# A change to a kernel

A Trainium2 kernel in raw Bass. Each change is traced through the code before it is run; then its result is given, and at the end why.

## The inputs

From the reference program:

~~~python
D_MODEL = 1024
BATCH = 1
SEQ = 256
DEPTH = 1
EPS = 1e-6
GRID_W = 64
D_MIX = D_MODEL
GLA_HEADS = 4
GLA_DK = 64
GLA_DV = 128
GLA_KEY_WIDTH = GLA_HEADS * GLA_DK
GLA_WIDTH = GLA_HEADS * GLA_DV
GLA_GATE_RANK = 16
GLA_GATE_NORM = 16.0
GLA_CHUNK = 64
ATT_HEADS = 8
ATT_KV_HEADS = 2
ATT_HEAD_DIM = 64
ATT_WIDTH = ATT_HEADS * ATT_HEAD_DIM
ATT_KV_WIDTH = ATT_KV_HEADS * ATT_HEAD_DIM
Q_BLOCK = 128
ROPE_THETA = 10000.0
N_GROUPS = 8
EXPERTS_PER_GROUP = 8
N_EXPERTS = N_GROUPS * EXPERTS_PER_GROUP
TOP_K = 2
D_EXPERT = 512
MOE_BLOCK = 128
IN_SIZES = (GLA_KEY_WIDTH, GLA_KEY_WIDTH, GLA_WIDTH, GLA_WIDTH,
            GLA_GATE_RANK, GLA_GATE_RANK,
            ATT_WIDTH, ATT_KV_WIDTH, ATT_KV_WIDTH)
D_IN = 2336
N_MEM = 256
NORM_EPS = 1e-6
NEG_INF = -1e30
MIX_WIDTH = D_MODEL
MOBA_WIDTH = MIX_WIDTH // 2
RET_WIDTH = MIX_WIDTH - MOBA_WIDTH
MOBA_HEAD_DIM = 64
MOBA_HEADS = MOBA_WIDTH // MOBA_HEAD_DIM
MOBA_BLOCK = 256
MOBA_TOPK = 3
MOBA_Q_BLOCK = 32
def setup_inputs(seed=0):
    out = dict(first_inputs(seed))
    for name, value in second_inputs(seed + 1).items():
        if name != "x":
            out[name + "_2"] = value
    return out
def setup_inputs(seed=0):
    import zlib
    import numpy as np
    out = dict(_drawn_inputs(seed))
    spreads = {}
    factors = {'gla_up_fwd_bias': 2.936,
     'gla_out_gain': 3.78,
     'q_norm_gain': 2.859,
     'k_norm_gain': 2.768,
     'b_group': 4.863,
     'b_expert': 5.897,
     'att_out_gain': 4.025,
     'norm2_gain': 2.816}
    for name, (base, spread) in spreads.items():
        noise = np.random.default_rng([zlib.crc32(name.encode()), seed]).standard_normal(out[name].shape)
        drawn = base * np.exp(spread * noise) if base else spread * noise
        out[name] = __import__('jax').numpy.asarray(drawn.astype(out[name].dtype))
    for name, factor in factors.items():
        out[name] = (out[name] * factor).astype(out[name].dtype)
    return out
~~~

## The kernel

This version passes the check below. Parts that the changes do not touch are left out, as marked.

~~~python
from contextlib import ExitStack
import numpy as np
import concourse.bass as bass
from concourse import mybir
F32 = mybir.dt.float32
I32 = mybir.dt.int32
ALU = mybir.AluOpType
ACT = mybir.ActivationFunctionType
AX = mybir.AxisListType
P = 128
SEQ, D = 256, 1024
TT = SEQ // P
# ... lines 13 to 15 left out
GATE_NORM = 16.0
GQA_H, GQA_KV, HD = 8, 2, 64
NG, EPG, NE, F_EXP = 8, 8, 64, 512
# ... lines 19 to 38 left out
RING, SLOT = 6, 4096
TOK = 32
BATCH = 4
# ... lines 42 to 47 left out
PRE_UNITS = 8
FAR = 4096.0
GQA_PAIRS = [(0, 2), (1, 3), (4, 6), (5, 7)]
MOE_UNITS = [(part, q) for q in range(BATCH) for part in ("gate", "up", "down")]
assert len(MOE_UNITS) == 2 * RING
def shape_constants():
# ... lines 54 to 57 left out
    half = GLA_CHUNK // 2
# ... lines 59 to 62 left out
    cols = {
# ... lines 64 to 68 left out
        "slot": np.tile(np.arange(TOK), (P, 1)),
# ... lines 70 to 84 left out
    at, n = {}, 0
    for name, a in cols.items():
        at[name] = (n, n + a.shape[1])
# ... lines 88 to 111 left out
def build(nc, t_in, consts, out):
    c1_at, c2_at = consts["c1_at"], consts["c2_at"]
    with ExitStack() as ctx:
# ... lines 115 to 121 stand in the diff
                ("n", "mix mix2 pc pf"),
                ("tp", "n1 mm mix n2 pm mix2 pc pf"),
                ("Ta", "n1 mm mix n2 pm mix2 pc cmix pf"),
                ("Tv", "n1 mm mix n2 pm mix2 pc cmix pf")):
# ... lines 126 to 141 left out
        for signal in ("sc", "nm", "exp", "scaled", "ptp", "PT", "pv"):
            for stage, base in (("gqa", 0), ("moba", 8), ("cross", 14)):
                counted[f"{stage}_{signal}"] = ("attention_" + signal, base, 1)
        for signal, name in (("gs_mm", "sc"), ("gs_tp", "ptp"), ("gs_act", "exp"), ("gs_dve", "PT")):
            counted[signal] = ("attention_" + name, 22, 1)
        for signal, base in (("gu_mm", 0), ("down_mm", 2 * GU_FIRST), ("down_fin", 2 * GU_FIRST + 4)):
            counted[signal] = ("ffn_mm", base, 1)
# ... lines 149 to 154 stand in the diff
        SUM_AT["co"] = SUM_AT["cq"] + 5
        counted["in2_T"], counted["down_T"] = ("down_T", 0, 1), ("down_T", SUM_AT["co"] + 5, 1)
# ... lines 157 to 180 left out
        def S(name):
            name = counted.get(name, (name,))[0]
            if name not in sems:
                sems[name] = ctx.enter_context(nc.semaphore(name))
            return sems[name]
        def at(name, value):
            _, base, stride = counted.get(name, (name, 0, 1))
            return S(name), base + stride * value
        ring = sb("ring", RING * SLOT)
        x = sb("x", TT * D).rearrange("p (t d) -> p t d", t=TT)
        xn = sb("xn", TT * D).rearrange("p (t d) -> p t d", t=TT)
        xT_ = sb("xT", KD * SEQ)
        xT = xT_.rearrange("p (k s) -> p k s", k=KD)
        mix_ = sb("mix", TT * D)
        mix = mix_.rearrange("p (t d) -> p t d", t=TT)
# ... lines 196 to 201 left out
        col_gain = sb("col_gain", 7 * KD).rearrange("p (r k) -> p r k", r=7)
# ... lines 203 to 206 left out
        def C1(name, lo=0, hi=None):
            a, b = c1_at[name]
            return c1[:, a + lo:(b if hi is None else a + hi)]
        def C2(name, lo=0, hi=None):
            a, b = c2_at[name]
            return c2[:, a + lo:(b if hi is None else a + hi)]
        ident = C1("ident")
        bank = [ctx.enter_context(nc.psum_tensor(f"bank{i}", [P, 512], F32)) for i in range(8)]
# ... lines 215 to 217 left out
        def slot(g):
            return ring[:, (g % RING) * SLOT:(g % RING + 1) * SLOT]
# ... lines 220 to 263 left out
        r8 = [temp(16).rearrange("p (t e) -> p t e", t=TT) for _ in range(6)]
        rg = [temp(16).rearrange("p (t e) -> p t e", t=TT) for _ in range(4)]
        rs = [temp(TT) for _ in range(12)]
# ... lines 267 to 395 left out
        def post_slot(u):
            return slot(POST_SLOTS[u % POST_RING])
        def post_wait(eng, u):
            eng.wait_ge(*at(f"w2_in{u % POST_RING}", 32 * (u // POST_RING + 1)))
# ... lines 400 to 413 stand in the diff
                sp.wait_ge(*at(*slot_read[g - RING]))
                u = OUT_G.index(g)
                sp.dma_start(slot(g).rearrange("p (k c) -> p k c", k=KD), chunks(t_in["w_out"][0])[:, :, 512 * u:512 * (u + 1)]
                             ).then_inc(S(f"w1_in{g % RING}"), 16)
            def moe_load(u, expert):
# ... lines 419 to 424 stand in the diff
                sp.dma_start(dst[:, :, 0:h], w[:, :, 0:h]).then_inc(S(f"moe_in{RING - 1}"), 16)
                sp.dma_start(dst[:, :, h:], w[:, :, h:]).then_inc(S("moe_half"), 16)
            def moe_slot_free(u, done):
                part, q = MOE_UNITS[u - RING]
                n = done + q + 1 if u >= RING else done - BATCH + q + 1
                sp.wait_ge(*at({"gate": "moe_g", "up": "moe_gu", "down": "moe_d"}[part], n))
            def experts_of(b, u):
                return bass.ds(b * BATCH + MOE_UNITS[u][1], 1)
            rows = chunks(t_in["w_ckv_2"][0])
# ... lines 434 to 439 stand in the diff
                else:
                    sp.wait_ge(*at(*slot_read[PRE_UNITS + u - RING]))
                moe_load(u, bass.ds(MOE_UNITS[u][1], 1))
                if u == 1:
                    sp.wait_ge(*at("mm_tp", TT))
                    resident(row_gain[:, 0, :], 6, 1, 0, "ckw_in")
                    sp.wait_ge(*at("rest_mm", 2))
                    sp.wait_ge(*at("gqa_qk", 1))
                    resident(c1[:, dead:dead + D], 7, 1, 0, "ckw_in")
                if PRE_UNITS + u - RING == SCRATCH:
                    sp.wait_ge(*at("mix_n", TT))
                    resident(aux[:, 0:4 * D], 0, 4, D, "cvw_in")
# ... lines 452 to 461 stand in the diff
                for u in range(RING, 2 * RING):
                    moe_slot_free(u, b * BATCH)
                    moe_load(u, experts_of(b, u))
                for u in range(RING):
# ... lines 466 to 473 left out
            sp.wait_ge(*at("rounds_ready", 1))
# ... lines 475 to 483 left out
            for u, (src, view, signal, value) in enumerate(post):
                if u < POST_RING:
                    part, q = MOE_UNITS[RING + (POST_SLOTS[u] - G2) % RING]
                    sp.wait_ge(S("moe_d" if part == "down" else "moe_gu"), rounds * NE + (q + 2 - BATCH))
                else:
                    sp.wait_ge(*at(post[u - POST_RING][2], post[u - POST_RING][3]))
                dst = view(post_slot(u))
                if isinstance(src, tuple):
                    for w in range(2):
                        sp.dma_start(dst[:, :, w, :], src[w]).then_inc(S(f"w2_in{u % POST_RING}"), 16)
                else:
                    h = src.shape[1] // 2
                    sp.dma_start(dst[:, 0:h, :], src[:, 0:h, :]).then_inc(S(f"w2_in{u % POST_RING}"), 16)
                    sp.dma_start(dst[:, h:, :], src[:, h:, :]).then_inc(S(f"w2_in{u % POST_RING}"), 16)
            for n, (t, lo, hi) in enumerate(((0, 0, D), (1, 0, 512), (1, 512, D))):
                sp.wait_ge(*at("ffn_x", n + 1))
                sp.dma_start(out_rows[:, t, lo:hi], x[:, t, lo:hi]).then_inc(S("stored"), 16)
            sp.wait_ge(*at("stored", 16 * 3))
        @block.gpsimd
        def _(pool):
            def load(dst, src, name):
                pool.dma_start(dst, src).then_inc(S(name), 16)
# ... lines 506 to 529 left out
                rstd_tile("n1", t, 0)
# ... lines 531 to 554 left out
                rstd_tile("n2", t, 4)
            pool.wait_ge(*at("gate_sum", 1))
            pool.tensor_tensor(r8[4], r8[1], rs[5].unsqueeze(2).to_broadcast([P, TT, EPG]), ALU.mult).then_inc(S("pool_chain"), 1)
            pool_chain[0] += 1
            pool.wait_ge(*at("pool_chain", pool_chain[0]))
            pool.tensor_tensor(gate_of.rearrange("p t (g e) -> p t g e", g=NG), rg[2].unsqueeze(3).to_broadcast([P, TT, NG, EPG]),
                               r8[4].unsqueeze(2).to_broadcast([P, TT, NG, EPG]), ALU.mult).then_inc(S("gates"), 1)
# ... lines 562 to 567 left out
                rstd_tile("pm", t, 38)
# ... lines 569 to 594 left out
        def _(pe):
            def transposes(name, src, t, b0=None):
# ... lines 597 to 599 left out
                for k in range(KD):
                    i = pe.transpose(bank[b0 + k // 4][:, (k % 4) * P:(k % 4 + 1) * P],
                                     src[:, t, k * P:(k + 1) * P], ident)
                i.then_inc(S(f"{name}_tp"), 1)
# ... lines 604 to 609 stand in the diff
            def product(name, lhsT, u, t, w, n=512, third=None, rows=None):
                for k in range(KD):
# ... lines 612 to 624 left out
            def linear_T(name, g, rhsT, j0=0, tiles=slice(0, SEQ), middle=None, free=None):
                w = post_slot(g).rearrange("p (k c) -> p k c", k=KD)
                lo, hi = tiles.start, tiles.stop
# ... lines 628 to 639 left out
            def cross_attention(lag):
# ... lines 641 to 673 left out
                for n in range(units + lag + 1):
                    if n < units:
                        scores(n)
                    if lag <= n < units + lag:
# ... lines 678 to 698 stand in the diff
                            if k == KD - 1:
                                i.then_inc(S("in_mm"), 1)
                            yield
            in_steps = in_products()
            def project(n):
# ... lines 704 to 710 stand in the diff
                if t == 0:
# ... lines 712 to 718 stand in the diff
                i = pe.transpose(bank[6][0:32, t * P:(t + 1) * P], proj[:, t, C_Z:C_Z + 32], ident)
            i.then_inc(S("zT_tp"), 1)
            pe.wait_ge(*at("colgain_in", 112))
            pe.transpose(bank[7][:, 0:7 * KD + 4], gain_rows, ident[0:7 * KD + 4, 0:7 * KD + 4]).then_inc(S("colgain_tp"), 1)
            project(6)
# ... lines 724 to 829 left out
            def out_part(u, t, part, gla_first=False):
                w = slot(OUT_G[u]).rearrange("p (k c) -> p k c", k=KD)
                pe.wait_ge(*at(f"w1_in{OUT_G[u] % RING}", 32))
                if part == "att":
                    pe.wait_ge(*at("att_o", t + 1))
                else:
                    wait_T("mix", t)
                for k in (range(4, KD) if part == "att" else range(4)):
                    a = att_oT[t][:, k - 4, :] if part == "att" else xT[:, k, t * P:(t + 1) * P]
                    i = pe.matmul(bank[product_bank("out", u, t)][:, :], a, w[:, k, :], start=(k == (0 if gla_first else 4)),
# ... lines 840 to 845 stand in the diff
                    if r == 0:
                        pe.wait_ge(*at("rest_exp", odd + 1))
# ... lines 848 to 936 left out
            def route(t, ks):
                if t == 0:
                    wait_T("n2", 0)
# ... lines 940 to 949 left out
            second_rows(0)
            out_part(1, 1, "att", True)
# ... lines 952 to 957 stand in the diff
                    i = pe.matmul(bank[2 + half][:, (k % 4) * P:(k % 4 + 1) * P], xn[:, t, k * P:(k + 1) * P], sel[:, t, :],
                                  start=(t == 0 and k % 4 == 0), stop=(t == TT - 1), skip_group_check=True)
                return i
            pe.wait_ge(*at("picked", 1))
# ... lines 962 to 968 stand in the diff
                first_gather(0, half)
# ... lines 970 to 976 stand in the diff
                first_gather(1, half).then_inc(S("moe_xg_mm"), 1)
# ... lines 978 to 986 left out
            with pe.Fori(0, rounds) as c, pe.Fori(0, NB) as b:
                it = c * NB + b
                def arrive(part, q):
                    u = MOE_UNITS.index((part, q))
                    pe.wait_ge(*at(f"moe_in{u % RING}", it * 32 + 16 * (u // RING + 1)))
# ... lines 992 to 1002 left out
                def memory_rows(q):
                    t, keys = q % 2, q // 2
                    weights, n, c = (ck_weights, CK_COLS, P + t * CK_COLS) if keys else (cv_weights, CV_COLS, t * CV_COLS)
                    if q == 0:
                        pe.wait_ge(*at("cvw_in", 48))
# ... lines 1008 to 1010 left out
                    for k in range(KD):
                        i = pe.matmul(bank[4][:, c:c + n], memT[:, k, t * P:(t + 1) * P],
# ... lines 1013 to 1018 stand in the diff
                        pe.wait_ge(*at("moe_y_a", it * (2 * BATCH) + 2 * q - 2))
                        pe.wait_ge(*at("moe_y_v", it * (2 * BATCH) + 2 * q - 2))
                    for k in range(4):
                        for m in range(4):
                            i = pe.matmul(bank[6 + q % 2][TOK * m:TOK * (m + 1), 0:SEQ],
# ... lines 1024 to 1026 left out
                def down_half(half):
                    q, w = BATCH - 1, slot(PRE_UNITS + 2 * RING - 1).rearrange("p (k c) -> p k c", k=4)
                    if half == 0:
                        arrive("down", q)
                        pe.wait_ge(*at("moe_hT", it * BATCH + q + 1))
                        pe.wait_ge(*at("moe_y_a", it * (2 * BATCH) + 2 * q - 2))
                        pe.wait_ge(*at("moe_y_v", it * (2 * BATCH) + 2 * q - 2))
                    else:
                        pe.wait_ge(*at("moe_half", it * 16 + 16))
                    for k in range(4):
                        for m in range(4):
                            c = 512 * half + P * m
                            i = pe.matmul(bank[7][TOK * m:TOK * (m + 1), P * half:P * (half + 1)],
                                          hT[:, q % 2, TOK * k:TOK * (k + 1)], w[:, k, c:c + P],
                                          start=(k == 0), stop=(k == 3), tile_position=(0, TOK * m))
                    i.then_inc(S("moe_d" if half else "moe_d0"), 1)
                def combine(t, half):
                    pe.wait_ge(*at("moe_y_a", it * (2 * BATCH) + 2 * BATCH - 1 + half))
                    pe.wait_ge(*at("moe_y_v", it * (2 * BATCH) + 2 * BATCH - 1 + half))
# ... lines 1046 to 1049 left out
                for q in range(BATCH):
# ... lines 1051 to 1068 left out
                    if q == 2:
                        memory_rows(3)
# ... lines 1071 to 1078 stand in the diff
            def unit_of(g):
                return post_slot(g).rearrange("p (k c) -> p k c", k=KD)
# ... lines 1081 to 1098 left out
            def in2_seven(u):
                (b11, b12, b21, b22), (t1, t2, t4) = in2_parts(u)
                s1, s2, s3, s4 = in2_S
                x00, x01, _, x11 = [gs_x[t][j] for t in range(TT) for j in range(2)]
# ... lines 1103 to 1300 left out
            def cq_products():
                (b11, b12, b21, b22), (t1, t2, t4) = in2_parts("cq")
                s1, s2, s3, s4 = in2_S
                x00, x01, _, x11 = [gs_x[t][j] for t in range(TT) for j in range(2)]
# ... lines 1305 to 1333 left out
            def co_products():
                (b11, b12, b21, b22), (t1, t2, t4) = in2_parts("co")
                s1, s2, s3, s4 = co_S
                x00, x01, _, x11 = [gs_x[t][j] for t in range(TT) for j in range(2)]
# ... lines 1338 to 1370 left out
            def gate_up_turn(i):
                _, quads, e11 = gate_up_buffers(i)
# ... lines 1373 to 1453 left out
        def _(act):
            A = nc.scalar.activation
            act_chain = [0]
            def link(i):
                i.then_inc(S("act_chain"), 1)
                act_chain[0] += 1
                act.wait_ge(*at("act_chain", act_chain[0]))
# ... lines 1461 to 1464 left out
            def square(name, src, col, junk, t):
                A(junk[:, t, :], src[:, t, :], ACT.Square, accum_out=stat[:, col + t:col + t + 1]
                  ).then_inc(S(f"{name}_ss"), 1)
            def evac_T(name, gain=None, dst=xT, tiles=range(TT), b0=(4, 6)):
                for t in tiles:
# ... lines 1470 to 1473 left out
                    else:
                        for k in range(4):
                            i = A(dst[:, k, t * P:(t + 1) * P], src[:, k * P:(k + 1) * P], ACT.Copy,
                                  scale=col_gain[:, gain, k:k + 1])
# ... lines 1478 to 1483 left out
            for r, name in enumerate(("g_pre_mix_2", "g_mem_2", "g_pre_cross_2", "g_pre_ffn_2",
                                      "norm2_gain", "final_gain")):
                act.dma_start(gain_rows[KD * (r + 1):KD * (r + 2), :], (t_in[name] if name == "final_gain" else t_in[name][0]).rearrange("(k p) -> k p", p=P)
                              ).then_inc(S("colgain_in"), 16)
            act.dma_start(gain_rows[7 * KD:7 * KD + 4, :], t_in["att_out_gain"][0].rearrange("(k p) -> k p", p=P)
                          ).then_inc(S("colgain_in"), 16)
            act.wait_ge(*at("colgain", 1))
# ... lines 1491 to 1498 stand in the diff
            act.wait_ge(*at("n1_rstd", 1))
            def in_evac(u):
                c, n = IN_UNITS[u]
                act.wait_ge(*at("in_mm", 2 * u + 1))
                A(proj[:, 0, c:c + n], bank[0][:, 0:n], ACT.Copy, scale=stat[:, 0:1]).then_inc(S("in_ev0"), 1)
# ... lines 1504 to 1522 left out
            for di in range(2):
                for ch in range(2):
# ... lines 1525 to 1530 left out
                    A(key_exp[:, i4, :, :].rearrange("p i t c -> p (i t) c")[:, :, o:o + GLA_CHUNK], b[:, :, 0, :], ACT.Exp,
                      scale=-1.0 / GATE_NORM).then_inc(S("sum_exp"), 1)
            for di in range(2):
                act.wait_ge(*at("rest_mm", di + 1))
                A(key_rest[:, di, :, :].rearrange("p t c -> p (t c)"), bank[6 + di][:, :], ACT.Exp,
                  scale=1.0 / GATE_NORM).then_inc(S("rest_exp"), 1)
# ... lines 1537 to 1540 left out
            for r in range(2):
                A(gqa_qT[:, 2 * r:2 * r + 2, :].rearrange("p r s -> p (r s)"), bank[2 + r][:, :], ACT.Copy,
                  scale=HD ** -0.5).then_inc(S("gqa_T"), 1)
# ... lines 1544 to 1552 left out
            def gla_copies(t):
                act.wait_ge(*at("gla_o", t + 1))
                for odd in range(2):
                    src = bank[6 + odd][:, 0:2 * P].rearrange("p (r d) -> p r d", r=2)
                    for dst, f, name in ((o_gla[:, t, :], ACT.Copy, "gla_oc"), (gate_tmp[:, 1, t, :], ACT.Square, "gla_sq")):
                        A(dst.rearrange("p (r o d) -> p r o d", r=2, o=2)[:, :, odd, :], src, f).then_inc(S(name), 1)
# ... lines 1559 to 1583 left out
            def second_evac(half):
                act.wait_ge(*at("n2_tp", 2 + half))
                for k in range(4):
                    i = A(xT[:, 4 * half + k, P:2 * P], bank[6 + half][:, k * P:(k + 1) * P], ACT.Copy,
                          scale=col_gain[:, 5, 4 * half + k:4 * half + k + 1])
                i.then_inc(S("n2_Ta"), 1)
            for t in range(TT):
# ... lines 1591 to 1597 stand in the diff
                    second_evac(1)
                act.wait_ge(*at("n2_rstd", t + 1))
                A(xn[:, t, :].rearrange("p (k q) -> p q k", k=KD), x[:, t, :].rearrange("p (q k) -> p q k", k=KD), ACT.Copy,
                  scale=stat[:, 4 + t:5 + t]).then_inc(S("n2_n"), 1)
            act.wait_ge(*at("route_d", 1))
            A(rg[1], rg[0], ACT.Exp).then_inc(S("route_e"), 1)
            act.wait_ge(*at("route_d", 2))
            A(r8[4], r8[2], ACT.Exp).then_inc(S("route_e"), 1)
# ... lines 1606 to 1617 left out
            with act.Fori(0, rounds) as c, act.Fori(0, NB) as b:
                it = c * NB + b
                def last_rows(half):
                    act.wait_ge(*at("moe_d" if half else "moe_d0", (it * BATCH + BATCH) if half else it + 1))
                    for m in (0, 2):
                        c0 = 512 * half + P * m
                        i = A(y_batch[TOK * (BATCH - 1):TOK * BATCH, c0:c0 + P],
                              bank[7][TOK * m:TOK * (m + 1), P * half:P * (half + 1)], ACT.Copy)
                    i.then_inc(S("moe_y_a"), 1)
                act.wait_ge(*at("moe_selT_tp", it + 1))
                A(sel_gateT, bank[5][:, 0:SEQ], ACT.Copy).then_inc(S("moe_selT"), 1)
                for q in range(BATCH):
                    rows_at = bass.ds(b * CV_COLS, CV_COLS)
                    homes = [(moe_v[:, :, rows_at], kept_v), (moe_k[:, :, rows_at], kept_k)]
                    homes = [(home, kept.rearrange("p (t c) -> p t c", t=TT)) for home, kept in homes]
                    if q == 2:
                        act.wait_ge(*at("cvw_in", 48))
# ... lines 1635 to 1650 left out
                    for m in (0, 2):
                        A(y_batch[TOK * q:TOK * (q + 1), SEQ * m:SEQ * (m + 1)],
                          bank[6 + q % 2][TOK * m:TOK * (m + 1), 0:SEQ], ACT.Copy).then_inc(S("moe_y_a"), 1)
            for t in range(TT):
                act.wait_ge(*at("pm_tp", 2 * t + 1))
                for k in range(4):
                    i = A(xT[:, k, t * P:(t + 1) * P], bank[4 + 2 * t][:, k * P:(k + 1) * P], ACT.Copy,
                          scale=col_gain[:, 1, k:k + 1])
# ... lines 1659 to 1662 left out
            def evac_even(name, n, dst_of, bank_of, scale=1.0):
                for u in range(n):
                    act.wait_ge(*at(f"{name}_mm", 2 * u + 1))
                    A(dst_of(u), bank_of(u), ACT.Copy, scale=scale).then_inc(S(f"{name}_ev0"), 1)
            def two_chunks(dst, j):
                return dst[:, 2 * j:2 * j + 2, :].rearrange("p k s -> p (k s)")
            squares("pm", x, 38, mix, lambda t: act.wait_ge(*at("x_final", t + 1)))
            def in2_first(u):
# ... lines 1671 to 1674 left out
                A(proj2[:, 1, c:c + SEQ], in2_bank[u][0][:, 0:SEQ], ACT.Copy, scale=r[1]).then_inc(S("in2_ev0"), 1)
            def in2_second(u):
                c, r = IN2_UNITS[u], [in2_scale[:, t:t + 1] for t in range(TT)]
                act.wait_ge(*at("in2_mm", IN2_MM[u] + 3))
                A(proj2[:, 0, c:c + SEQ], in2_bank[u][0][:, 0:SEQ], ACT.Copy, scale=r[0]).then_inc(S("in2_ev0"), 1)
            def in2_evac(u):
# ... lines 1681 to 1683 left out
                A(proj2[:, 0, IN2_UNITS[u]:IN2_UNITS[u] + 512], bank[0][:, :], ACT.Copy, scale=in2_scale[:, 0:1]).then_inc(S("in2_ev0"), 1)
# ... lines 1685 to 1703 left out
            for r in range(2):
                act.wait_ge(*at("m_tp", r + 1))
                A(two_chunks(m_qT, r), bank[2 + r][:, :], ACT.Copy, scale=HD ** -0.5).then_inc(S("m_T"), 1)
# ... lines 1707 to 1778 left out
            A(two_chunks(c_qT, 0), bank[0][:, :], ACT.Copy, scale=CROSS_D ** -0.5).then_inc(S("cq_ev0"), 1)
# ... lines 1780 to 1827 left out
            for n, c in enumerate(LAST_PARTS):
                act.wait_ge(*at("down_ev1", n + 1))
                A(xn[:, 1, c], y[:, 1, c], ACT.Square, scale=D ** -0.5, accum_out=stat[:, 114 + n:115 + n]).then_inc(S("last_ss"), 1)
        @block.vector
        def _(dve):
            V = nc.vector
            dve_chain = [0]
            V.memset(xn[:, 0, 0:P], 0.0).then_inc(S("clock_in"), 1)
            def link(i):
                i.then_inc(S("dve_chain"), 1)
                dve_chain[0] += 1
                dve.wait_ge(*at("dve_chain", dve_chain[0]))
# ... lines 1840 to 1848 left out
            def evac_T(name, gain=None, dst=xT, tiles=range(TT), b0=(4, 6)):
                for t in tiles:
# ... lines 1851 to 1854 left out
                    else:
                        i = V.tensor_tensor(dst[:, 4:8, t * P:(t + 1) * P], src[:, :].rearrange("p (k s) -> p k s", k=4),
                                            col_gain[:, gain, 4:8].unsqueeze(2).to_broadcast([P, 4, P]), ALU.mult)
                    i.then_inc(S(f"{name}_Tv"), 1)
# ... lines 1859 to 1869 stand in the diff
                dve.wait_ge(*at("in_mm", 2 * u + 2))
                V.tensor_scalar(proj[:, 1, c:c + n], bank[1][:, 0:n], stat[:, 1:2], None, ALU.mult
# ... lines 1872 to 1876 left out
            dve.wait_ge(*at("colgain_tp", 2))
            V.tensor_copy(att_col, bank[7][:, 7 * KD:7 * KD + 4])
            link(V.tensor_copy(col_gain[:, 1:, :].rearrange("p r k -> p (r k)"), bank[7][:, KD:7 * KD]))
            V.tensor_tensor(col_gain[:, 1, :], col_gain[:, 1, :], col_gain[:, 6, :], ALU.mult).then_inc(S("colgain"), 1)
# ... lines 1881 to 1893 left out
            for t in range(TT):
                dve.wait_ge(*at("gate_ln", t + 1))
                V.scalar_tensor_tensor(la[:, t, :], bank[6 + t][:, :], 0.0, gate_tmp[:, 0, t, :], ALU.min,
                                       ALU.subtract).then_inc(S("la"), 1)
# ... lines 1898 to 1944 left out
            def gqa_max(n):
                t, h = n // 4, GQA_PAIRS[n % 4][0]
                dve.wait_ge(*at("gqa_sc", n + 1))
                V.tensor_reduce(negmax[:, 8 * t + h:8 * t + h + 3:2], bank[2 + n % 2][:, :].rearrange("p (j s) -> p j s", j=2),
                                AX.X, ALU.max, negate=True).then_inc(S("gqa_nm"), 1)
# ... lines 1950 to 2060 left out
            evac_T("n2", 5, tiles=(0,))
# ... lines 2062 to 2068 left out
            V.tensor_scalar(slots_now, C1("slot"), -float(TOK), None, ALU.add).then_inc(S("moe_round"), 1)
            add_out("out", 1, 1)
            lg, le = logits[:, :, 0:NG], logits[:, :, NG:]
            def over(v, n):
                return v.unsqueeze(2).to_broadcast([P, TT, n])
            def pick(t, between=None):
# ... lines 2075 to 2095 left out
                V.scalar_tensor_tensor(picked[:, t, :].rearrange("p (g e) -> p g e", g=NG),
                                       r8[3][:, t, :].unsqueeze(1).to_broadcast([P, NG, EPG]), 1.5,
                                       group.unsqueeze(2).to_broadcast([P, NG, EPG]), ALU.is_lt, ALU.mult).then_inc(S("picked"), 1)
# ... lines 2099 to 2110 left out
            def select(b):
                for t in range(TT):
                    i = V.tensor_tensor(sel[:, t, :].rearrange("p (q j) -> p q j", q=BATCH),
# ... lines 2114 to 2128 stand in the diff
                            moe_gain[:, 0:4].unsqueeze(2).to_broadcast([P, 4, P]), ALU.mult).then_inc(S("moe_xg_a"), 1)
            V.tensor_scalar(place[:, :, NE:], place[:, :, 0:BATCH], -float(TOK), None, ALU.add)
            dve.wait_ge(*at("route_e", 1))
            V.tensor_reduce(rs[3], rg[1], AX.X, ALU.add)
# ... lines 2133 to 2136 left out
            V.reciprocal(rs[5], rs[5]).then_inc(S("gate_sum"), 1)
            rounds = dve.value_load(rounds_i[0:1, 0:1], min_val=1, max_val=MAX_ROUNDS)
            def gathered(it):
                dve.wait_ge(*at("moe_xg_mm", it * 2 + 2))
                V.tensor_tensor(xg[:, 4:8, :], bank[3][:, :].rearrange("p (k s) -> p k s", k=4),
                                moe_gain[:, 4:8].unsqueeze(2).to_broadcast([P, 4, P]), ALU.mult).then_inc(S("moe_xg_v"), 1)
            dve.wait_ge(*at("gates", 1))
            with dve.Fori(0, rounds) as c:
                V.tensor_scalar(slots_now, slots_now, float(TOK), None, ALU.add).then_inc(S("moe_round"), 1)
                dve.wait_ge(*at("moe_round", c + 2))
                V.tensor_scalar(first_round, first_round, -1.0, 0.0, ALU.add, ALU.max)
                with dve.Fori(0, NB) as b:
# ... lines 2149 to 2159 left out
                    select(bass.ds(b * BATCH + BATCH, BATCH))
                    def last_rows(half):
                        dve.wait_ge(*at("moe_d" if half else "moe_d0", (it * BATCH + BATCH) if half else it + 1))
                        for m in (1, 3):
                            c0 = 512 * half + P * m
                            i = V.tensor_copy(y_batch[TOK * (BATCH - 1):TOK * BATCH, c0:c0 + P],
                                              bank[7][TOK * m:TOK * (m + 1), P * half:P * (half + 1)])
                        i.then_inc(S("moe_y_v"), 1)
                    def add(n):
                        half, t = n // 2, n % 2
                        xs = x[:, t, half * 512:(half + 1) * 512]
                        dve.wait_ge(*at("moe_cmb", it * 4 + n + 1))
                        V.tensor_tensor(xs, xs, bank[2 * t + half][:, :], ALU.add).then_inc(S("moe_xadd"), 1)
                    for q in range(BATCH):
# ... lines 2174 to 2186 left out
                        for m in (1, 3):
                            V.tensor_copy(y_batch[TOK * q:TOK * (q + 1), SEQ * m:SEQ * (m + 1)],
                                          bank[6 + q % 2][TOK * m:TOK * (m + 1), 0:SEQ]).then_inc(S("moe_y_v"), 1)
# ... lines 2190 to 2206 left out
            for t in range(TT):
                dve.wait_ge(*at("pm_tp", 2 * t + 2))
                V.tensor_tensor(xT[:, 4:8, t * P:(t + 1) * P], bank[5 + 2 * t][:, :].rearrange("p (k s) -> p k s", k=4),
                                col_gain[:, 1, 4:8].unsqueeze(2).to_broadcast([P, 4, P]), ALU.mult).then_inc(S("pm_Tv"), 1)
# ... lines 2211 to 2214 left out
            def in2_sums(u, *parts):
                (b11, b12, b21, b22), (t1, t2, t4) = in2_parts(u)
                for part in parts:
                    if part == "t1":
                        post_wait(dve, SEVEN_UNIT.get(u, u))
                        V.tensor_tensor(t1, b12, b11, ALU.subtract).then_inc(S("in2_T"), 1)
                    elif part == "t2":
                        dve.wait_ge(*in2_sum(u, "t1"))
                        V.tensor_tensor(t2, b22, t1, ALU.subtract).then_inc(S("in2_T"), 1)
                    elif part == "b12":
                        V.tensor_tensor(b12, b22, b12, ALU.subtract).then_inc(S("in2_T"), 1)
                    else:
                        dve.wait_ge(*in2_sum(u, "t2"))
                        V.tensor_tensor(t4, b21, t2, ALU.subtract).then_inc(S("in2_T"), 1)
# ... lines 2229 to 2270 left out
            def rope(c0, nh, hw, name, between=None):
                v = proj2[:, :, c0:c0 + nh * HD].rearrange("p t (h d) -> p t h d", d=HD)
                lo, hi = v[:, :, :, 0:hw], v[:, :, :, hw:2 * hw]
# ... lines 2274 to 2640 left out
def kernel(**inputs):
# ... lines 2642 to 2644 left out
    arrays, t_in = {}, {}
# ... lines 2646 to 2649 left out
        t_in[name] = dram(f"in_{name}_dram", np.ascontiguousarray(inputs[name]))
# ... lines 2651 to 2657 left out
~~~

## The check

Each version is built for the chip and then run in the instruction-level simulator with its race detector on. The run must end, and the outputs must be finite and agree with the reference within bounds. A version can fail by a data race, a semaphore race, a deadlock, NaN or inf, wrong values, a read of memory that it has not written, or a refusal by the build. The simulator fills memory that was never written with NaN and refuses most reads of bytes that still belong to an earlier tile.

## Change 1, to the kernel above

~~~diff
--- before.py
+++ after.py
@@ -115,7 +115,7 @@
         def sb(name, cols, dt=F32):
             return ctx.enter_context(nc.sbuf_tensor(name, [P, cols], dt))
         sems, counted = {}, {}
-        STAGE_COUNTS = {("pm", "tp"): 4, ("n2", "tp"): 3, ("n2", "Ta"): 3, ("n2", "Tv"): 1}
+        STAGE_COUNTS = {("n1", "Tv"): 3, ("pm", "tp"): 4, ("n2", "tp"): 3, ("n2", "Ta"): 3, ("n2", "Tv"): 1}
         for signal, stages in (
                 ("ss", "n1 mm att n2 fin pm om+pc oc+pf of"),
                 ("rstd", "n1 mm gqa att n2 fin pm ret om+pc oc+pf of"),
@@ -149,6 +149,7 @@
         for signal, name, base in (("w1_second", "late_in0", 0), ("w1_third", "late_in1", 0),
                                    ("w2_in3", "late_in0", 16), ("w2_in4", "late_in1", 16)):
             counted[signal] = (name, base, 1)
+        counted["moe_head"], counted["out_gla"] = ("w1_in1", 32, 1), ("colgain_tp", 2, 1)
         FIRST_QUARTERS = ("w1_first", "w1_second", "w1_third", "w1_in0")
         SUM_AT = {u: 4 * i for i, u in enumerate(IN2_SEVEN)}
         SUM_AT["cq"] = 4 * len(IN2_SEVEN)
@@ -400,14 +401,17 @@
         block = ctx.enter_context(nc.Block())
         @block.sync
         def _(sp):
-            for t in range(TT):
+            def load_x(t):
                 sp.dma_start(x[:, t, :], x_rows[:, t, :]).then_inc(S(f"x_in{t}"), 16)
+            load_x(0)
             for g, (c, n) in enumerate(IN_UNITS):
                 src = chunks(t_in["w_in"][0])[:, :, c:c + n]
                 dst = slot(g)[:, 0:KD * n].rearrange("p (k c) -> p k c", k=KD)
                 if g == 0:
                     for k, signal in enumerate(FIRST_QUARTERS):
                         sp.dma_start(dst[:, 2 * k:2 * k + 2, :], src[:, 2 * k:2 * k + 2, :]).then_inc(S(signal), 16)
+                        if k == 0:
+                            load_x(1)
                 else:
                     sp.dma_start(dst, src).then_inc(S(f"w1_in{g}"), 16)
             for g in range(RING, PRE_UNITS):
@@ -419,6 +423,13 @@
                 part, _ = MOE_UNITS[u]
                 w = t_in["w_" + part][0, expert].rearrange("e (p k) c -> p (e k c)", p=P)
                 sp.dma_start(slot(PRE_UNITS + u), w).then_inc(S(f"moe_in{u % RING}"), 16)
+            def split_load(expert):
+                w = t_in["w_down"][0, expert].rearrange("e (p k) c -> p (e k c)", p=P)
+                dst, h = slot(PRE_UNITS + RING - 1), SLOT // 2
+                sp.wait_ge(*at("out_gla", 1))
+                sp.dma_start(dst[:, 0:h], w[:, 0:h]).then_inc(S("moe_head"), 16)
+                sp.wait_ge(*at("out_mm", TT + 2))
+                sp.dma_start(dst[:, h:], w[:, h:]).then_inc(S(f"moe_in{RING - 1}"), 16)
             def last_load(expert):
                 w = t_in["w_down"][0, expert].rearrange("e (p k) c -> p (e k) c", p=P)
                 dst, h = slot(PRE_UNITS + 2 * RING - 1).rearrange("p (k c) -> p k c", k=4), D // 2
@@ -434,6 +445,9 @@
             def resident(dst, k, n, c, signal):
                 sp.dma_start(dst.rearrange("p (k c) -> p k c", k=n), rows[:, k:k + n, c:c + D]).then_inc(S(signal), 16)
             for u in range(RING):
+                if u == RING - 1:
+                    split_load(bass.ds(MOE_UNITS[u][1], 1))
+                    break
                 if PRE_UNITS + u - RING == SCRATCH:
                     sp.wait_ge(*at("gla_o", TT))
                     sp.wait_ge(*at("gqa_pv", len(GQA_PAIRS) * TT))
@@ -452,10 +466,10 @@
                     resident(aux[:, 7168:8192], 1, 1, 0, "ckw_in")
                     resident(aux[:, 4096:6144], 2, 2, 0, "ckw_in")
                     resident(ck_rows, 4, 2, 0, "ckw_in")
+                    sp.wait_ge(*at("out_mm", TT))
+                    resident(mix_[:, :], 6, 2, D, "cvw_in")
             sp.wait_ge(*at("route_mm", TT))
-            sp.wait_ge(*at("n2_n", TT))
             resident(xT_[:, :], 4, 2, D, "cvw_in")
-            resident(mix_[:, :], 6, 2, D, "cvw_in")
             sp.wait_ge(*at("picked", TT))
             resident(aux[:, 6144:7168], 0, 1, 0, "ckw_in")
             with sp.Fori(0, NB - 1) as b:
@@ -604,6 +618,9 @@
             def keep_clock(n, free):
                 for _ in range(n):
                     pe.matmul(bank[free][:, 0:P], xn[:, 0, 0:P], xn[:, 0, 0:P], start=True, stop=True)
+            def keep_warm(n, free):
+                for _ in range(n):
+                    pe.matmul(bank[free][:, 0:P], ident, ident, start=True, stop=True)
             def wait_T(name, t):
                 pe.wait_ge(*at(f"{name}_Ta", t + 1))
                 pe.wait_ge(*at(f"{name}_Tv", t + 1))
@@ -678,21 +695,24 @@
                         turn(n - lag)
                     if n > lag:
                         values(n - lag - 1)
+            FIRST_ORDER = [(0, 0), (2, 0), (0, 1), (2, 1), (4, 0), (4, 1), (6, 0), (6, 1)]
             def in_products():
                 for u, (c, n) in enumerate(IN_UNITS):
                     w = slot(u)[:, 0:KD * n].rearrange("p (k c) -> p k c", k=KD)
                     if u > 0:
                         pe.wait_ge(*at(f"w1_in{u}", 16))
-                    for lo, t in ([(2 * q, t) for q in range(4) for t in range(TT)] if u == 0 else ((0, 0), (0, 1))):
+                    for lo, t in (FIRST_ORDER if u == 0 else ((0, 0), (0, 1))):
                         if u > 0:
                             pe.wait_ge(*at(f"in_ev{t}", u))
                         else:
-                            if lo == 0 or (lo, t) == (4, 1):
-                                pe.wait_ge(*at("n1_Ta" if (lo < 4) == (t == 0) else "n1_Tv", t + 1))
                             if t == 0:
                                 pe.wait_ge(*at(FIRST_QUARTERS[lo // 2], 16))
-                            if (lo, t) == (4, 0):
-                                pe.wait_ge(*at("n1_Tv", 1))
+                                if lo < 4:
+                                    pe.wait_ge(*at("n1_Tv", 1 + lo // 2))
+                            elif lo == 0:
+                                pe.wait_ge(*at("n1_Tv", 3))
+                            if lo == 4:
+                                pe.wait_ge(*at("n1_Ta", t + 1))
                         for k in range(lo, lo + 2 if u == 0 else KD):
                             i = pe.matmul(bank[t][:, 0:n], xT[:, k, t * P:(t + 1) * P], w[:, k, :], start=(k == 0),
                                           stop=(k == KD - 1))
@@ -704,7 +724,7 @@
                 for _ in range(n):
                     next(in_steps)
             pe.wait_ge(*at("clock_in", 1))
-            keep_clock(12, 0)
+            keep_clock(8, 0)
             pe.wait_ge(*at("c1_in", 16))
             for t in range(TT):
                 pe.wait_ge(*at(f"x_in{t}", 16))
@@ -712,7 +732,7 @@
                     pe.wait_ge(*at("firstgain_in", 16))
                     pe.transpose(bank[3][:, 0:KD], gain_rows[0:KD, :], ident[0:KD, 0:KD]).then_inc(S("colgain_tp"), 1)
                 transposes("n1", x, t, 4 + 2 * t)
-            project(24)
+                project(2 if t == 0 else 22)
             for t in range(TT):
                 pe.wait_ge(*at(f"in_ev{t}", 1))
             for t in range(TT):
@@ -840,6 +860,8 @@
                                   stop=(k == (KD - 1 if gla_first else 3)))
                 if part == ("att" if gla_first else "gla"):
                     i.then_inc(S("out_mm"), 1)
+                elif gla_first:
+                    i.then_inc(S("out_gla"), 1)
             def gla_scores(r):
                 pe.wait_ge(*at("gla_qk", 3 + r))
                 for odd in range(2):
@@ -952,6 +974,7 @@
             route(0, range(KD))
             second_rows(1)
             route(1, range(0, 4))
+            keep_warm(2, 2)
             route(1, range(4, KD))
             def first_gather(t, half):
                 for k in range(4 * half, 4 * half + 4):
@@ -962,7 +985,7 @@
             pe.matmul(bank[4][:, 0:NE], C1("before"), picked[:, 0, :], start=True, stop=True).then_inc(S("place_mm"), 1)
             pe.matmul(bank[5][:, 0:NE], C1("ones"), picked[:, 0, :], start=True, stop=False)
             pe.matmul(bank[7][:, 0:NE], C1("ones"), picked[:, 0, :], start=True, stop=False)
-            keep_clock(2, 6)
+            keep_warm(4, 6)
             pe.wait_ge(*at("n2_n", 1))
             pe.wait_ge(*at("moe_sel", 0))
             for half in range(2):
@@ -970,7 +993,7 @@
             pe.wait_ge(*at("picked", 2))
             pe.matmul(bank[5][:, 0:NE], C1("before"), picked[:, 1, :], start=False, stop=True).then_inc(S("place_mm"), 1)
             pe.matmul(bank[7][:, 0:NE], C1("ones"), picked[:, 1, :], start=False, stop=True).then_inc(S("total_mm"), 1)
-            keep_clock(2, 6)
+            keep_warm(3, 6)
             pe.wait_ge(*at("n2_n", TT))
             pe.wait_ge(*at("moe_sel", 1))
             for half in range(2):
@@ -1013,6 +1036,8 @@
                                       weights[k][:, bass.ds(b * n, n)], start=(k == 0), stop=(k == KD - 1))
                 def down(q):
                     arrive("down", q)
+                    if q == 1:
+                        pe.wait_ge(*at("moe_head", 16))
                     w = slot(PRE_UNITS + MOE_UNITS.index(("down", q))).rearrange("p (k c) -> p k c", k=4)
                     pe.wait_ge(*at("moe_hT", it * BATCH + q + 1))
                     if q >= 2:
@@ -1071,8 +1096,8 @@
                     if q < BATCH - 1:
                         down(q)
                 down_half(0)
+                down_half(1)
                 combine(0, 0)
-                down_half(1)
                 combine(1, 0)
                 combine(0, 1)
                 combine(1, 1)
@@ -1491,8 +1516,8 @@
             for t in range(TT):
                 act.wait_ge(*at("n1_tp", t + 1))
                 for k in range(4):
-                    i = A(xT[:, 4 * t + k, t * P:(t + 1) * P], bank[4 + 3 * t][:, k * P:(k + 1) * P], ACT.Copy,
-                          scale=col_gain[:, 0, 4 * t + k:4 * t + k + 1])
+                    i = A(xT[:, 4 + k, t * P:(t + 1) * P], bank[5 + 2 * t][:, k * P:(k + 1) * P], ACT.Copy,
+                          scale=col_gain[:, 0, 4 + k:5 + k])
                 i.then_inc(S("n1_Ta"), 1)
             squares("n1", x, 0, mix, lambda t: act.wait_ge(*at(f"x_in{t}", 16)))
             act.dma_start(c1[:, P + 32:], consts["c1"][:, P + 32:]).then_inc(S("c1_rest"), 16)
@@ -1591,7 +1616,7 @@
                 if t == 1:
                     second_evac(0)
                 act.wait_ge(*at(f"out_ev{t}", 2))
-                square("n2", x, 4, mix, t)
+                square("n2", x, 4, xn, t)
                 if t == 0:
                     evac_T("n2", 5, tiles=(0,))
                 else:
@@ -1859,11 +1884,11 @@
             dve.wait_ge(*at("colgain_tp", 1))
             V.tensor_copy(col_gain[:, 0, :], bank[3][:, 0:KD]).then_inc(S("colgain"), 1)
             dve.wait_ge(*at("colgain", 1))
-            for t in range(TT):
-                k = slice(4 - 4 * t, 8 - 4 * t)
+            for t, lo, hi in ((0, 0, 2), (0, 2, 4), (1, 0, 4)):
                 dve.wait_ge(*at("n1_tp", t + 1))
-                V.tensor_tensor(xT[:, k, t * P:(t + 1) * P], bank[5 + t][:, :].rearrange("p (k s) -> p k s", k=4),
-                                col_gain[:, 0, k].unsqueeze(2).to_broadcast([P, 4, P]), ALU.mult).then_inc(S("n1_Tv"), 1)
+                V.tensor_tensor(xT[:, lo:hi, t * P:(t + 1) * P],
+                                bank[4 + 2 * t][:, lo * P:hi * P].rearrange("p (k s) -> p k s", k=hi - lo),
+                                col_gain[:, 0, lo:hi].unsqueeze(2).to_broadcast([P, hi - lo, P]), ALU.mult).then_inc(S("n1_Tv"), 1)
             dve.wait_ge(*at("n1_rstd", 2))
             def in_evac(u):
                 c, n = IN_UNITS[u]
@@ -2114,15 +2139,15 @@
                                         slots_now.unsqueeze(1).to_broadcast([P, BATCH, TOK]),
                                         place[:, t, b].unsqueeze(2).to_broadcast([P, BATCH, TOK]), ALU.is_equal)
                 i.then_inc(S("moe_sel"), 1)
-            V.tensor_tensor(rg[0], lg, over(rs[0], NG), ALU.subtract).then_inc(S("route_d"), 1)
-            link(V.tensor_reduce(rs[1], r8[0], AX.X, ALU.max))
-            V.tensor_tensor(r8[2], r8[0], over(rs[1], EPG), ALU.subtract).then_inc(S("route_d"), 1)
-            V.tensor_scalar(r8[5], r8[3], 1.5, None, ALU.is_lt)
             dve.wait_ge(*at("total_mm", 1))
             link(V.tensor_reduce(rs[2][0:1, 0:1], bank[7][0:1, 0:NE], AX.X, ALU.max))
             link(V.tensor_scalar(rounds_f[0:1, 0:7], C1("rounds")[0:1, :], rs[2][0:1, 0:1], 1.0, ALU.is_lt, ALU.add,
                                  accum_out=rounds_f[0:1, 7:8]))
             V.tensor_copy(rounds_i[0:1, 0:1], rounds_f[0:1, 7:8]).then_inc(S("rounds_ready"), 1)
+            V.tensor_tensor(rg[0], lg, over(rs[0], NG), ALU.subtract).then_inc(S("route_d"), 1)
+            V.tensor_scalar(r8[5], r8[3], 1.5, None, ALU.is_lt)
+            link(V.tensor_reduce(rs[1], r8[0], AX.X, ALU.max))
+            V.tensor_tensor(r8[2], r8[0], over(rs[1], EPG), ALU.subtract).then_inc(S("route_d"), 1)
             dve.wait_ge(*at("moegain_in", 16))
             dve.wait_ge(*at("moe_xg_mm", 1))
             V.tensor_tensor(xg[:, 0:4, :], bank[2][:, :].rearrange("p (k s) -> p k s", k=4),
~~~

### Trace

1. The hunks, in order.
 - `STAGE_COUNTS` gives ("n1","Tv") a count of 3.
 - `moe_head` is aliased to `w1_in1` base 32, and `out_gla` to `colgain_tp` base 2.
 - SP issues x tile 1 after the first weight quarter.
 - `split_load` fills slot 13 % 6 = 1 in halves. The loop breaks at u = 5.
 - The `mix_` load moves up behind `out_mm` 2, and the `n2_n` wait goes.
 - `keep_warm` is new and reads `ident`. `FIRST_ORDER` and its waits are new.
 - `keep_clock` drops from 12 to 8, and `project(24)` becomes 2 + 22.
 - `out_part` increments `out_gla`. `keep_warm` writes banks 2 and 6.
 - `down(1)` waits for `moe_head`.
 - `down_half(1)` moves ahead of `combine(0, 0)`; bank 7.
 - The n1 evacuations are redistributed over banks 4 to 7. The n2 square writes junk to `xn`. The DVE routing statistics are reordered.

2. First products. DVE writes k 0:2 and 2:4 of t=0 from bank 4, then k 0:4 of t=1 from bank 6: `n1_Tv` = 1, 2, 3. ACT writes k 4:8 from bank `5 + 2 * t`, which is 5 then 7. Transposes put k=0..3 in bank 4+2t and k=4..7 in the next bank, so sources and gains match.
 PE trips: (0,0) waits quarter 0 and Tv 1. (2,0) waits quarter 1 and Tv 2. (0,1) waits Tv 3. (2,1) needs nothing new. (4,0) waits quarter 2 and Ta 1. (4,1) waits Ta 2. (6,0) waits quarter 3, and (6,1) is covered. Each bank starts at k=0 and stops at k=7, and `in_mm` still fires for t=0 before t=1. One yield per matmul gives 2 + 22 = 24. The first two need only tile 0, whose transposes precede them, so no cycle forms.

3. Split load. Can the head overwrite live w_out data? Slot 1 held g=7, viewed as k=8 by 512 columns. Columns 0:2048 are k 0..3 (gla) and the rest k 4..7 (att). The `out_gla` increment rides on the k=3 gla matmul of a `gla_first` call, and the printed such group is (1,1). The second half waits `out_mm` 4. PE matmuls complete in program order, as the Trainium skill's TensorE page states, so earlier gla readers are done if they were issued earlier. The call itself is in left-out lines.
 Counts: `w1_in1` gets 16 from g=1 and 16 from g=7, then 16 from the head, making 48 = 32 + 16. The first PE wait for 32 in `out_part(1, ...)` precedes `out_gla`, so the head cannot satisfy it. `colgain_tp` reaches 2 in the prologue and 3 here. Unit 5 is ("down", 1), and `moe_in5` still receives one 16. Later trips reload unit 5 whole under `moe_in5`, with `moe_head` already met. Closed on the printed lines.

4. Does the break skip a needed load? Only u=5 is affected. By the line numbers, the aux and `mix_` residents sit under the SCRATCH test. SCRATCH = u + 2 would be 7 for u=5, but g=7 is an output weight slot. Nothing is skipped. The added wait for `out_mm` 2 asks for PE work whose weights were loaded earlier, so it makes no visible cycle.

5. `mix_` is overwritten earlier. The old n2 square used it as junk; `square("n2", x, 4, xn, t)` no longer does. Other late readers of mix are in omitted lines. The `xT_` load needs `route_mm`, which stays. Both `keep_clock(2, 6)` calls near the `xn` square now read `ident`. Any remaining `keep_clock` in the omitted part cannot be judged.

6. `keep_warm(2, 2)`: bank 2 is next written by `first_gather(0, 0)` with start. That gather waits only for `picked` 1, so bank 2 is unlikely to carry t=1 logits; the route bank is left out. Bank 6 was already the filler bank, after `second_evac(0)` drained it.

7. DVE order. `rg[0]` is still `route_d` 1 and `r8[2]` is `route_d` 2. `rs[1]` is linked before use. The earlier `total_mm` wait needs picked 2 and `n2_n` 1, and ACT produces `n2_n` before waiting on `route_d`. No cycle.

8. The MoE tail. `down_half(0)` writes `bank[7][TOK*m:TOK*(m+1), 0:128]` and increments `moe_d0`. ACT `last_rows(0)` then reads bank 7 columns 0:128 in quadrants 0 and 2, and DVE reads them in quadrants 1 and 3. Each adds one to `moe_y_a` or `moe_y_v`.
 `down_half(1)` writes `bank[7][..., 128:256]` in all four quadrants. What orders it after those reads? For half=1 its only wait is `moe_half` at `it * 16 + 16`. The `moe_y_a`/`moe_y_v` waits lie in the half=0 branch with value 2*3-2 = 4, which concerns q=1.

9. In the old order `combine(0, 0)` stood between. It waits `moe_y_a` and `moe_y_v` at it*8 + 2*4 - 1 = 7: two each for q=0,1,2 make 6, and `last_rows(0)` makes 7. So PE touched bank 7 again only after both readers had finished. Now the wait for 7 comes after `down_half(1)`. For it=0: PE increments `moe_d0`, ACT and DVE start reading bank 7, and PE, if `moe_half` is 16, begins writing bank 7 at once.

10. Do disjoint columns excuse this? No. The Trainium skill's PSUM page says any two engines on one bank × 32-partition quadrant collide even at disjoint columns, and asks for semaphore guards by bank. ACT against DVE is safe through different quadrants, but PE against either shares a quadrant. `moe_half` at `it * 16 + 16` does not follow these reads: they can only start after `moe_d0`, and no printed wait in `last_load` mentions `moe_y`. Even a late arrival would be timing, not order.

11. Weighing: the prologue, split load and routing close on printed lines, apart from omitted readers. The moved `down_half(1)` removes the only guard between the bank 7 reads and the next PE write, in every loop trip. The values would likely be right by address, so the forecast is a reported PSUM bank conflict, with a pass possible only if the detector compares bytes alone.

Verdict before the run: it fails with a data race (chance of passing: 22 in 100).

### Result

The version failed with a data race.

~~~text
PsumBankConflict: PSUM bank conflict (core 0): DVE READ(bank7) and the earlier PE WRITE(bank7) both use PSUM bank 7, partitions 32-63, and nothing orders them: the earlier instruction is PE instruction #810 and engine DVE is only synchronized with PE instructions through #800.
Prior Instruction I-1624 :  PE Matmult out=[dt.float32@bank7_set+16512:[[512, 32], [1, 128]]] in=[dt.float32@ring_set+6784:[[24576, 128], [1, 128]], dt.float32@big_set+3952:[[6144, 128], [1, 32]]] start_tensor_calc=False stop_tensor_calc=False tile_size=(128, 32) tile_position=(0, 32) 
Current Instruction I-4101 : DVE TensorCopy wait:S[moe_d0]>=R[DVE_tmp_4034] out=[dt.float32@big_set+589952:[[6144, 32], [1, 128]]] in=[dt.float32@bank7_set+16384:[[512, 32], [1, 128]]] 
~~~

## Trying a fix

Steps 8 to 10 found this. PE #810 is `down_half(1)` at k=2, m=1: its output starts at column 128 of bank 7. `moe_d0` orders the DVE read of column 0 only through #800. ACT's reads in quadrants 0 and 2 are exposed likewise. The second half needs a bank of its own.

~~~diff
--- before.py
+++ after.py
@@ -1059,8 +1059,10 @@
                     else:
                         pe.wait_ge(*at("moe_half", it * 16 + 16))
+                        pe.wait_ge(*at("moe_y_a", it * (2 * BATCH) + 2 * q))
+                        pe.wait_ge(*at("moe_y_v", it * (2 * BATCH) + 2 * q))
                     for k in range(4):
                         for m in range(4):
                             c = 512 * half + P * m
-                            i = pe.matmul(bank[7][TOK * m:TOK * (m + 1), P * half:P * (half + 1)],
+                            i = pe.matmul(bank[7 - half][TOK * m:TOK * (m + 1), P * half:P * (half + 1)],
                                           hT[:, q % 2, TOK * k:TOK * (k + 1)], w[:, k, c:c + P],
                                           start=(k == 0), stop=(k == 3), tile_position=(0, TOK * m))
@@ -1648,5 +1650,5 @@
                         c0 = 512 * half + P * m
                         i = A(y_batch[TOK * (BATCH - 1):TOK * BATCH, c0:c0 + P],
-                              bank[7][TOK * m:TOK * (m + 1), P * half:P * (half + 1)], ACT.Copy)
+                              bank[7 - half][TOK * m:TOK * (m + 1), P * half:P * (half + 1)], ACT.Copy)
                     i.then_inc(S("moe_y_a"), 1)
                 act.wait_ge(*at("moe_selT_tp", it + 1))
@@ -2189,5 +2191,5 @@
                             c0 = 512 * half + P * m
                             i = V.tensor_copy(y_batch[TOK * (BATCH - 1):TOK * BATCH, c0:c0 + P],
-                                              bank[7][TOK * m:TOK * (m + 1), P * half:P * (half + 1)])
+                                              bank[7 - half][TOK * m:TOK * (m + 1), P * half:P * (half + 1)])
                         i.then_inc(S("moe_y_v"), 1)
                     def add(n):
~~~

Half 1 goes to bank 6, last read for q=2. Six counts of `moe_y_a` and `moe_y_v` per trip cover those readers; the old `combine(0, 0)` waited for seven in the same place, so six should be reachable. `combine(0, 1)` waits for eight before the next trip writes bank 6. The moved `down_half(1)` no longer waits for `last_rows(0)`. The risks are a left-out user of bank 6 and a second fault after the first loop trip. Chance of passing: 83 in 100.

The patched version passed the check.

The run confirms that the conflict is gone and that nothing else fails; the patched version was not run on a chip. The patch cures the fault: half 1 no longer shares bank 7 with half 0, and six counts cover the q = 2 readers of bank 6. "needs a bank of its own" is too strong: a wait for seven before half 1 would order bank 7 too.

## Why change 1 failed

The deciding rule is on the PSUM page of the Trainium skill, and the check enforces it: two engines on one bank × quadrant need ordering even at disjoint columns. The page measures `PSUM_COLLISION` and wrong reads for such overlaps, so a chip is exposed too (not run). Before the change, the wait for seven in `combine(0, 0)` protected these lines.

The trace in hindsight. The forecast was right, and steps 8 to 10 decided it. The result confirms the DVE pair; the ACT pair in quadrants 0 and 2 follows from the same lines but is not named by the message.

Step 6 is false in "That gather waits only for `picked` 1": PE also waits for `n2_n` 1 before it, and the code has a `moe_sel` wait there too.

Steps 3, 4, 5 and 6 rested partly on left-out lines: the gla call, the value of SCRATCH, other readers of mix, and the route bank. The patched version passes with those hunks unchanged, so the check finds no fault there; no run tested any of them alone.

To carry over. When matmuls are moved ahead of a block that waited on the readers of their PSUM bank, list the waits left in front of them and compare by bank and quadrant, not by column.
